# Revised per-slab row splits for the output stores of the conditioned scale-and-shift kernel

A Trainium2 kernel in Tile, reviewed for correctness before it was run.

## The reference

~~~python
import numpy as np
def setup_inputs():
    batch, seq, dim = 32, 512, 256
    cond_dim = 64
    return {
        "x": np.random.randn(batch, seq, dim).astype(np.float32),
        "conditioning": np.random.randn(batch, cond_dim).astype(np.float32),
        "gamma_proj": np.random.randn(cond_dim, dim).astype(np.float32),
        "beta_proj": np.random.randn(cond_dim, dim).astype(np.float32),
    }
def reference(x: np.ndarray, conditioning: np.ndarray, gamma_proj: np.ndarray,
              beta_proj: np.ndarray) -> np.ndarray:
    gamma = conditioning @ gamma_proj
    beta = conditioning @ beta_proj
    return (x * (1 + gamma[:, None, :]) + beta[:, None, :]).astype(np.float32)
import numpy as _np_drawn
_drawn = setup_inputs
def setup_inputs():
    _np_drawn.random.seed(118095936)
    return _drawn()
~~~

## The kernel before

This version passed the check below.

~~~python
import dataclasses
from contextlib import ExitStack
import concourse.bass as bass
import concourse.tile as tile
from concourse import bass_utils, mybir
from concourse._compat import with_exitstack
from concourse.masks import make_identity
@with_exitstack
def kernel_body(
    ctx: ExitStack,
    tc: tile.TileContext,
    x: bass.AP,
    conditioning: bass.AP,
    gamma_proj: bass.AP,
    beta_proj: bass.AP,
    out: bass.AP,
):
    nc = tc.nc
    f32 = mybir.dt.float32
    ALU = mybir.AluOpType
    batch, seq, dim = x.shape
    cond_dim = conditioning.shape[1]
    P = 128
    SLABS = 4
    BS = batch // SLABS
    REP = P // BS
    ROWS = BS * seq // P
    assert SLABS * BS == batch and REP * BS == P and ROWS * REP == seq
    x_v = x.flatten_outer_dims().rearrange("(s p r) d -> s p r d", s=SLABS, p=P)
    o_v = out.flatten_outer_dims().rearrange("(s p r) d -> s p r d", s=SLABS, p=P)
    LOADS = {0: [8, 8, 8, 8]}
    STORES = {0: (16, 32), 1: (32,), 2: (32,), 3: (16, 32)}
    GROUP = 16
    ON_DVE = 11
    consts = ctx.enter_context(tc.tile_pool(name="consts", bufs=1))
    xpool = ctx.enter_context(tc.tile_pool(name="xpool", bufs=1))
    psum = ctx.enter_context(tc.tile_pool(name="psum", bufs=1, space=bass.MemoryType.PSUM))
    cond_s = consts.tile([batch, cond_dim], f32)
    nc.scalar.dma_start(out=cond_s, in_=conditioning)
    gbproj = consts.tile([cond_dim, 2 * dim], f32)
    nc.scalar.dma_start(out=gbproj[:, :dim], in_=gamma_proj)
    nc.scalar.dma_start(out=gbproj[:, dim:], in_=beta_proj)
    slabs = []
    for s in range(SLABS):
        xs = xpool.tile([P, ROWS, dim], f32, name=f"xs{s}")
        slabs.append(xs)
        r = 0
        for n in LOADS.get(s, [ROWS]):
            nc.sync.dma_start(out=xs[:, r : r + n, :], in_=x_v[s, :, r : r + n, :])
            r += n
        assert r == ROWS
    ident = consts.tile([batch, batch], f32)
    make_identity(nc, ident)
    rident = consts.tile([batch, batch * REP], f32)
    nc.vector.tensor_copy(
        out=rident.rearrange("p (b g) -> p b g", g=REP),
        in_=ident.to_broadcast([batch, batch, REP]),
    )
    cond_T_p = psum.tile([cond_dim, batch * REP], f32)
    nc.tensor.matmul(cond_T_p, lhsT=cond_s, rhs=rident, start=True, stop=True)
    cond_T = consts.tile([cond_dim, batch * REP], f32)
    nc.vector.tensor_copy(out=cond_T, in_=cond_T_p)
    gb_p, gb_s = [], []
    for s in range(SLABS):
        p_t = psum.tile([P, 2 * dim], f32, name=f"gb_p{s}")
        nc.tensor.matmul(p_t, lhsT=cond_T[:, s * P : (s + 1) * P], rhs=gbproj,
                         start=True, stop=True)
        s_t = consts.tile([P, 2 * dim], f32, name=f"gb_s{s}")
        nc.scalar.activation(out=s_t[:, :dim], in_=p_t[:, :dim],
                             func=mybir.ActivationFunctionType.Identity,
                             bias=1.0, scale=1.0)
        nc.scalar.copy(out=s_t[:, dim:], in_=p_t[:, dim:])
        gb_p.append(p_t)
        gb_s.append(s_t)
    def rows(t, n):
        return bass.AP(tensor=t.tensor, offset=t.offset, ap=[t.ap[0], [0, n], t.ap[1]])
    for s in range(SLABS):
        xs = slabs[s]
        g_p, b_p = gb_p[s][:, :dim], gb_p[s][:, dim:]
        g_s, b_s = gb_s[s][:, :dim], gb_s[s][:, dim:]
        for r0 in range(0, ROWS, GROUP):
            v = xs[:, r0 : r0 + ON_DVE, :]
            w = xs[:, r0 + ON_DVE : r0 + GROUP, :]
            nv, nw = ON_DVE, GROUP - ON_DVE
            nc.vector.scalar_tensor_tensor(out=v, in0=rows(g_p, nv), scalar=1.0, in1=v,
                                           op0=ALU.add, op1=ALU.mult)
            nc.gpsimd.tensor_tensor(out=w, in0=w, in1=rows(g_s, nw), op=ALU.mult)
            nc.vector.tensor_add(out=v, in0=v, in1=rows(b_p, nv))
            nc.gpsimd.tensor_tensor(out=w, in0=w, in1=rows(b_s, nw), op=ALU.add)
            done = r0 + GROUP
            if done in STORES[s]:
                e0 = 0
                for e1 in STORES[s]:
                    if r0 < e1 <= done or STORES[s] == (ROWS,):
                        nc.scalar.dma_start(out=o_v[s, :, e0:e1, :], in_=xs[:, e0:e1, :])
                    e0 = e1
_INS = ['x', 'conditioning', 'gamma_proj', 'beta_proj']
_OUTS = [((32, 512, 256), 'float32')]
def kernel(**inputs):
    import numpy as _np
    import concourse.bacc as _bacc
    import concourse.tile as _tile
    from concourse import mybir as _mybir
    from concourse.bass_utils import run_bass_kernel_spmd as _run
    nc = _bacc.Bacc("TRN2", target_bir_lowering=False, num_devices=1)
    arrays, args = {}, []
    for name in _INS:
        a = _np.ascontiguousarray(inputs[name])
        if a.dtype.kind in "iu":
            a = a.astype(_np.int64)
        arrays[f"in_{name}_dram"] = a
        args.append(nc.dram_tensor(f"in_{name}_dram", a.shape, _mybir.dt.from_np(a.dtype), kind="ExternalInput").ap())
    for i, (shape, dtype) in enumerate(_OUTS):
        dt = _mybir.dt.from_np(_np.dtype(dtype))
        args.append(nc.dram_tensor(f"out_{i}_dram", shape, dt, kind="ExternalOutput").ap())
    with _tile.TileContext(nc) as tc:
        kernel_body(tc, *args)
    r = _run(nc, [arrays], core_ids=[0])
    got = tuple(r.results[0][f"out_{i}_dram"] for i in range(len(_OUTS)))
    return got[0]
~~~

## The change

The kernel computes `x * (1 + gamma) + beta` over four slabs of 128 partitions by 32 rows, with the rows shared between the vector and GPSIMD engines. The change re-splits the output stores. Slab 0 is divided at rows 2, 8 and 32, so that its output leaves in small pieces first and a large one after, and slab 3 leaves in one 32-row transfer instead of two halves. Loads, projections and arithmetic stay as they were.

~~~diff
--- before.py
+++ after.py
@@ -28,9 +28,9 @@
     assert SLABS * BS == batch and REP * BS == P and ROWS * REP == seq
     x_v = x.flatten_outer_dims().rearrange("(s p r) d -> s p r d", s=SLABS, p=P)
     o_v = out.flatten_outer_dims().rearrange("(s p r) d -> s p r d", s=SLABS, p=P)
     LOADS = {0: [8, 8, 8, 8]}
-    STORES = {0: (16, 32), 1: (32,), 2: (32,), 3: (16, 32)}
+    STORES = {0: (2, 8, 32), 1: (32,), 2: (32,), 3: (32,)}
     GROUP = 16
     ON_DVE = 11
     consts = ctx.enter_context(tc.tile_pool(name="consts", bufs=1))
     xpool = ctx.enter_context(tc.tile_pool(name="xpool", bufs=1))
~~~

## The check

The check is the build for the chip, then a run in the instruction-level simulator with its race detector on. The run must end, and the outputs must be finite and agree with the reference within bounds. The ways it can end:

A. it passes
B. a data race: two accesses to the same memory (SBUF, PSUM or DRAM) that nothing orders, a PSUM bank conflict among them
C. a semaphore race: a wait that different increments can meet, or an increment or clear that is not ordered with a wait and can change what the wait sees
D. deadlock or hang: instructions wait on each other for ever, whether the build finds the cycle, the simulator stops, or the run times out
E. NaN or inf turns up in an output or on the way
F. wrong values: finite, but they differ from the reference by more than the check allows
G. a read of memory that was never written or still holds another tile's data, or an access out of bounds
H. the build refuses the kernel: no space, an operand or instruction that the hardware rules do not allow, or a check of the builder such as low-precision accumulation
I. the chip stops the program with an error

## The review, before the run

The only edit is the `STORES` table, so the store loop that consumes it carries the most risk.

**Store coverage.** With `batch=32`, `seq=512`, `P=128` and `SLABS=4`, the sizes are `BS=8`, `REP=16` and `ROWS=32`. `GROUP=16` gives two trips per slab: `r0=0` with `done=16`, and `r0=16` with `done=32`. A store is considered only under `if done in STORES[s]`. An edge is then issued only if `r0 < e1 <= done`, or if the table entry equals `(ROWS,)`.

- Slabs 1, 2 and 3, `(32,)`: `done=16` is absent. At `done=32`, `e0=0` and `e1=32`, so rows 0:32 are stored. Coverage is complete, the new slab 3 entry included.
- Slab 0, `(2, 8, 32)`, first trip: `done=16` is not in the tuple, so nothing is issued. This is the trip on which edges 2 and 8 would satisfy `0 < e1 <= 16`.
- Slab 0, second trip: `done=32` is in the tuple.
  - `e1=2`: `16 < 2` is false and the tuple is not `(32,)`, so nothing is issued, yet `e0 = e1` moves `e0` to 2.
  - `e1=8`: `16 < 8` is false, nothing is issued, and `e0` becomes 8.
  - `e1=32`: `16 < 32 <= 32` holds, so `xs[:, 8:32, :]` is stored.

Rows 0:8 of every partition in slab 0 are computed in SBUF and never sent to DRAM. That is 128 × 8 = 1024 output rows, or 262,144 elements, 1/16 of the output. They are sequence positions 32k to 32k+7 of batches 0 to 7. The old entry `(16, 32)` worked because each edge coincided with a value of `done`. The edges 2 and 8 lie inside a group, and no assertion checks store coverage as `assert r == ROWS` checks the loads.

**What the check sees.** No other instruction writes `out`. No instruction reads those DRAM bytes either, so no read of unwritten memory is flagged inside the program. Since the simulator fills unwritten memory with NaN, the output array should come back with NaN in those rows and fail the finiteness test. If the harness zeroed the output buffer, the same rows would be finite and wrong instead.

**Ordering of the remaining stores.** Each store reads `xs` after the vector and GPSIMD updates in program order, and Tile derives the waits from those accesses. The slab 0 store of rows 8:32 overlaps both groups and must wait for both engines in both. The store ranges in DRAM are disjoint. No race or semaphore reuse is added.

**Slots.** Each `xs{s}` has its own name in a `bufs=1` pool, so no slab is reused while a store is in flight. There is no slot cycle and no wait without a producer. The missing stores add no waits.

**Space.** Slabs take 4 × 32 KiB = 128 KiB per partition. The constants add roughly 15 KiB, well under the usable SBUF. PSUM holds `cond_T_p` and four `gb_p` tiles, each 512 fp32 and so one bank, which makes 5 of 8 banks.

**Engine rules.** In the slab loop GPSIMD reads only `w`, `g_s` and `b_s`, all in SBUF. Each vector instruction of the slab loop takes one PSUM input and one SBUF input. Each matmul is a single group with `start=True, stop=True` on a whole bank. None of this changed.

**Numerics and layout.** Vector rows apply `1 + gamma` through `scalar=1.0, op0=ALU.add`; GPSIMD rows get it from `bias=1.0` in the activation. `rident` repeats each batch column 16 times, matching 16 partitions per batch. This is unchanged from the passing version.

**Least trusted place:** `if done in STORES[s]` together with the edge filter, for `STORES[0]`.

Chances: A 2%, B 1%, C 1%, D 1%, E 74%, F 17%, G 3%, H 1%, I 0%.

Forecast: E.

## The result

The version produced NaN or inf.

~~~text
output 0 (32, 512, 256): relative error nan (under 2e-2 is asked for); farthest at (0, 0, 0): nan for 1.0450587272644043; 262144 of 4194304 elements are not finite
~~~

## Why

**The fault.** The table entry `STORES = {0: (2, 8, 32), ...}` no longer fits the loop that consumes it. That loop only issues stores at group boundaries. With `ROWS=32` and `GROUP=16`, each slab makes two trips, ending with `done=16` and `done=32`.

Two conditions guard each store. The outer one is `if done in STORES[s]:`. The inner one is `if r0 < e1 <= done or STORES[s] == (ROWS,):`. For slab 0 they play out as follows.

- First trip, `r0=0`, `done=16`: 16 is not in `(2, 8, 32)`, so the edge loop is skipped. Only on this trip could edges 2 and 8 satisfy `0 < e1 <= 16`.
- Second trip, `r0=16`, `done=32`: 32 is in the tuple, so the edge loop runs. Edge 2 fails `16 < 2`. Edge 8 fails `16 < 8`. The tuple is not `(32,)`, so the second clause does not help. Still, `e0 = e1` runs for both, leaving `e0=8`. Edge 32 passes, and the store covers `xs[:, 8:32, :]`.

Rows 0 to 7 of every partition of slab 0 therefore get no store. `o_v` places row `r` of partition `p` of slab 0 at flat row `32p + r`. The missing output is batches 0 to 7, sequence positions with remainder 0 to 7 modulo 32.

**The message.** The missing elements number 128 partitions × 8 rows × 256 columns = 262,144. The tool reports exactly `262144 of 4194304 elements are not finite`. Its reported position `(0, 0, 0)` is slab 0, partition 0, row 0, inside the gap. The simulator fills unwritten memory with NaN, and no instruction reads the output back, so the gap shows up only in the final comparison.

**The repair.** No repair is shown. The smallest one is to put slab 0 back to its earlier entry (not run):

`STORES = {0: (16, 32), 1: (32,), 2: (32,), 3: (32,)}`

Every edge is then a value of `done`: the first trip stores 0:16 and the second stores 16:32. The previous version passed with this entry for slab 0 and with `(32,)` for slabs 1 and 2. This cures the omission; it does not merely hide it.

To keep the edges 2 and 8, the loop must change instead (not run): remove the outer `if done in STORES[s]:` and reduce the inner test to `if r0 < e1 <= done:`. For slab 0 the first trip then stores 0:2 and 2:8, and the second stores 8:32. The clause `or STORES[s] == (ROWS,)` has to go along with the outer test. Otherwise a `(32,)` slab would issue its full store at `done=16`, before its second group is computed, and again at `done=32`.

**Not involved.** The new slab 3 entry `(32,)` stores rows 0:32 at `done=32`, like slabs 1 and 2. The loads, matmuls, activations and elementwise instructions are unchanged from the passing version.

**Not settled.** The message gives one position and a count, not a list of the bad elements. With a relative error of `nan`, it also does not show that the remaining elements agree with the reference.

## On a chip

Yes: the program contains no DMA for those 1024 output rows, so on a chip their DRAM bytes would keep whatever they held before, and the result would be wrong unless those bytes already happened to hold the right values. This rests on the code. The NaN is the simulator's fill, and nothing shown says what a chip's output buffer would hold.

## The review in hindsight

The review was right in both cause and letter. The deciding step was to run the edge loop for slab 0 on both trips with numbers: "`done=16` is not in the tuple, so nothing is issued", followed by "nothing is issued, yet `e0 = e1` moves `e0` to 2" and then to 8. This showed that the only trip on which the small edges qualify is the trip that the outer test skips.

It then counted the gap as 262,144 elements, the number the tool reported. It separated E from G by noting that no instruction reads the unwritten DRAM bytes. It separated E from F by the NaN fill, while saying what a zeroed output buffer would have given. No real flaw in the argument shows against the result.

## What to carry to other kernels

When a change edits a table of split points, run the loop that consumes it for every entry and confirm that the issued ranges join up from 0 to the full length. Look especially at edges that fall inside a group when issuing is tied to group ends, and at a running start such as `e0 = e1` that advances even when nothing was issued. Loads here were protected by `assert r == ROWS`; stores need an equivalent coverage check, because an omitted store to an output that no instruction reads back, as here, raises no error in the program and has to be found by comparing the output.
